# A change to a kernel

A Trainium2 kernel in Tile. Each change is traced through the code before it is run; then its result is given, and at the end why.

## The inputs

From the reference program:

~~~python
D_MODEL = 1024
BATCH = 1
SEQ = 256
DEPTH = 2
N_MIXERS = 2
N_A = (DEPTH + 1) // 2
N_B = DEPTH // 2
SSM_EXPAND = 2
D_INNER = SSM_EXPAND * D_MODEL
SSM_HEAD_DIM = 64
SSM_HEADS = D_INNER // SSM_HEAD_DIM
SSM_GROUPS = 8
SSM_HPG = SSM_HEADS // SSM_GROUPS
SSM_STATE = 128
CONV_K = 4
CONV_DIM = D_INNER + 2 * SSM_GROUPS * SSM_STATE
SSM_IN_DIM = D_INNER + CONV_DIM + SSM_HEADS
NORM_GROUP = D_INNER // SSM_GROUPS
CHUNK = 128
DT_MIN = 0.001
DT_MAX = 0.1
MLA_HEADS = 16
Q_LORA = 384
KV_LORA = 256
QK_NOPE = 64
QK_ROPE = 32
V_DIM = 64
QK_DIM = QK_NOPE + QK_ROPE
MLA_IN_DIM = Q_LORA + KV_LORA + QK_ROPE
ROPE_THETA = 10000.0
Q_BLOCK = 128
D_FF = 2816
EPS = 1e-6
kernel_name = "hybrid_ssd_mla_macaron_trunk"
~~~

The reference program's inputs, by name, type and shape:

~~~text
x: float32 [1, 256, 1024]
positions: int32 [1, 256]
norm_w: float32 [2, 3, 1024]
ffn_w_gate: float32 [2, 2, 1024, 2816]
ffn_w_up: float32 [2, 2, 1024, 2816]
ffn_w_down: float32 [2, 2, 2816, 1024]
ssm_w_in: float32 [1, 1024, 6176]
ssm_conv_w: float32 [1, 4, 4096]
ssm_conv_b: float32 [1, 4096]
ssm_dt_bias: float32 [1, 32]
ssm_a_log: float32 [1, 32]
ssm_d: float32 [1, 32]
ssm_norm_w: float32 [1, 2048]
ssm_w_out: float32 [1, 2048, 1024]
mla_w_in: float32 [1, 1024, 672]
mla_q_a_norm: float32 [1, 384]
mla_kv_a_norm: float32 [1, 256]
mla_w_q_b: float32 [1, 384, 1536]
mla_w_kv_b: float32 [1, 256, 2048]
mla_q_norm: float32 [1, 96]
mla_k_norm: float32 [1, 96]
mla_w_out: float32 [1, 1024, 1024]
~~~

## The kernel

This version passes the check below. Parts that the changes do not touch are left out, as marked.

~~~python
import math
from contextlib import ExitStack
import numpy as np
import concourse.bass as bass
import concourse.tile as tile
from concourse import mybir
from concourse._compat import with_exitstack
F32 = mybir.dt.float32
F32R = mybir.dt.float32r
BF16 = mybir.dt.bfloat16
I32 = mybir.dt.int32
AF = mybir.ActivationFunctionType
ALU = mybir.AluOpType
AX = mybir.AxisListType
PSUM = bass.MemoryType.PSUM
P = 128
T = 256
NB = T // P
D = 1024
KD = D // P
FF = 2816
KF = FF // P
DI = 2048
HD = 64
NH = 32
NG = 8
KC = 4
EPS = 1e-6
QL, KVL, NOPE, ROPE, VD, MH = 384, 256, 64, 32, 64, 16
QK = NOPE + ROPE
UNIT = 8
NARROW = 32
THETA = 10000.0
AHEAD, SPLIT = 4, 5
S_NW, S_CW, S_CB, S_DS, S_SN, S_QA, S_KA = 0, 48, 176, 208, 224, 240, 243
S_DTB, S_AL, S_QN, S_KN, S_QC, S_KC, S_END = 245, 309, 373, 469, 565, 566, 567
C_ID, C_U, C_TM, C_NEG, C_IF, C_END = 0, 128, 256, 384, 512, 528
def unit_sizes():
    def cut(n):
        return [UNIT] * (n // UNIT) + ([n % UNIT] if n % UNIT else [])
    ffn = cut(KF * KD * 2) + cut(KD * KF)
    narrow = [KD * NARROW // P]
    ssm = narrow + [UNIT] * 64
    mla = cut(KD * 5) + narrow + ([8] + [6, 3] * 2 + [8]) * 2 + cut(64)
    before = ffn + ssm + ffn + ffn
    return before + mla + ffn, len(ffn), len(before)
SIZES, SSM0, MLA0 = unit_sizes()
HALVED = KD // 2
POOL_UNITS = [MLA0 + n for n in range(18, 26)]
EARLY = (MLA0 + 6, MLA0 + 11, MLA0 + 12, MLA0 + 17)
EARLY_BC = tuple(SSM0 + n for n in range(1, 5))
class Stream:
    def __init__(self, nc, wpool, src):
        self.nc, self.pool, self.src = nc, wpool, src
        self.sizes = SIZES
        self.offs = [0]
        for n in self.sizes:
            self.offs.append(self.offs[-1] + n * P * P)
        self.raw, self.parts = {}, {}
        self.loaded = self.split = 0
        self.unit, self.pos = 0, 0
        self.tc, self.behind = None, None
        self.limit = len(SIZES)
    def load(self, upto):
        while self.loaded < min(upto, len(self.sizes)):
# ... lines 66 to 70 left out
            t = self.pool.tile([P, UNIT * P], F32, tag="raw", name="raw", bufs=AHEAD)
            src = self.src[self.offs[u] : self.offs[u + 1]].rearrange("(p c) -> p c", p=P)
            for c in self.pieces(u):
                if u < HALVED:
                    next(self.beside)
                self.nc.sync.dma_start(t[:, c], src[:, c])
            self.raw[u] = t
            self.loaded += 1
    def pieces(self, u, count=1):
        n = self.sizes[u] * P
        w = n // (2 if u < HALVED else count)
        return [slice(c, c + w) for c in range(0, n, w)]
    def cut(self, upto):
        while self.split < min(upto, len(self.sizes)):
# ... lines 85 to 89 left out
            self.load(u + 1)
            raw = self.raw.pop(u)
            self.split += 1
            if self.sizes[u] == KD * NARROW // P:
                t = self.pool.tile([P, UNIT * P], F32R, tag="whi", name="whi", bufs=SPLIT)
# ... lines 95 to 102 left out
            hi = self.pool.tile([P, UNIT * P], F32R, tag="whi", name="whi", bufs=SPLIT)
            lo = self.pool.tile([P, UNIT * P], F32R, tag="wlo", name="wlo", bufs=SPLIT)
# ... lines 105 to 107 left out
            for c in self.pieces(u, 4 if u in POOL_UNITS else 1):
                ins = eng.tensor_tensor(
                    out=lo[:, c], in0=raw[:, c], in1=hi[:, c].bitcast(F32), op=ALU.subtract
                )
                if u in POOL_UNITS and self.behind is not None:
                    self.tc.add_manual_dep(
                        ins.ins, self.behind.ins.name,
                        mybir.DependencyInfo(
                            mybir.DependencyClass.Sync, mybir.DependencyReason.DATA
                        ),
                        reason="the port that DVE and Pool share",
                    )
            self.parts[u] = (hi, lo)
    def early(self, pool, u, tags=None):
        n = self.sizes[u] * P
        raw = self.pool.tile([P, UNIT * P], F32, tag="raw", name="raw", bufs=AHEAD)
# ... lines 124 to 126 left out
        if tags is None:
            hi = pool.tile([P, n], F32R, tag=f"hi{u}", name=f"hi{u}", bufs=1)
            lo = pool.tile([P, n], F32R, tag=f"lo{u}", name=f"lo{u}", bufs=1)
        else:
            hi, lo = (
                pool.tile([P, n], F32R, tag=t, name=f"{w}{u}", bufs=b)
                for w, (t, b) in zip(("hi", "lo"), tags)
            )
        self.nc.scalar.copy(hi, raw[:, :n])
        eng = self.nc.gpsimd if tags is None else self.nc.vector
        eng.tensor_tensor(
            out=lo, in0=raw[:, :n], in1=hi.bitcast(F32), op=ALU.subtract
        )
        self.parts[u] = (hi, lo)
    def ahead(self):
        self.load(self.unit + SPLIT)
        self.cut(min(self.unit + SPLIT - 1, self.limit))
    def narrow(self):
        assert self.pos == 0
        self.ahead()
        self.unit += 1
        return self.parts.pop(self.unit - 1)
    def next(self, n=1):
        if self.pos == 0:
            self.ahead()
        hi, lo = self.parts[self.unit]
        s = slice(self.pos * P, (self.pos + n) * P)
        self.pos += n
        assert self.pos <= self.sizes[self.unit]
        if self.pos == self.sizes[self.unit]:
            self.parts.pop(self.unit)
            self.unit, self.pos = self.unit + 1, 0
        return hi[:, s], lo[:, s]
@with_exitstack
def trunk(ctx: ExitStack, tc: tile.TileContext, xt, pos, wts, small, consts, out):
    nc = tc.nc
    cp = ctx.enter_context(tc.tile_pool(name="cp", bufs=1))
    wp = ctx.enter_context(tc.tile_pool(name="wp", bufs=4))
    sp = ctx.enter_context(tc.tile_pool(name="sp", bufs=2))
    dp = ctx.enter_context(tc.tile_pool(name="dp", bufs=1, space=bass.MemoryType.DRAM))
    psa = ctx.enter_context(tc.tile_pool(name="psa", bufs=4, space=PSUM))
    psm = ctx.enter_context(tc.tile_pool(name="psm", bufs=4, space=PSUM))
    sm = cp.tile([P, S_END], F32, name="sm")
    cst = cp.tile([P, C_END], F32, name="cst")
    x = cp.tile([P, KD, T], F32, name="x")
    xp = cp.tile([P, KD, 2, T], F32R, name="xp")
    xh, xl = xp[:, :, 0], xp[:, :, 1]
    ones = cp.tile([P, 1], F32, name="ones")
    nc.gpsimd.memset(ones, 1.0)
    used = cp.tile([P, 1], F32, name="used")
    nc.scalar.copy(used, ones)
    nw = cp.tile([P, KD], F32, name="nw")
    nc.gpsimd.dma_start(nw, small[:, S_NW : S_NW + KD])
    def load_x():
        for d in range(KD):
            yield nc.sync.dma_start(x[:, d], xt[:, d])
    ws = Stream(nc, wp, wts)
    ws.tc = tc
    ws.beside = load_x()
    ws.load(HALVED)
    ident = cst[:, C_ID : C_ID + P]
    mhalf = cp.tile([P, 32], F32, name="mhalf")
    nc.gpsimd.memset(mhalf, -0.5)
    def acc_ps():
        return psa.tile([P, 2 * T], F32, tag="acc", name="acc")
    def misc_ps():
        return psm.tile([P, 2 * T], F32, tag="misc", name="misc")
    def mm3(o, w, h, l, start, stop):
        nc.tensor.matmul(o, w[0], h, start=start, stop=False)
        nc.tensor.matmul(o, w[0], l, start=False, stop=False)
        nc.tensor.matmul(o, w[1], h, start=False, stop=stop)
    def mm2(o, w, hl, start, stop):
        ops = [
            (o, w[0], hl.rearrange("p a t -> p (a t)")),
            (o[:, :T], w[1], hl[:, 0]),
        ]
        for i, (dst, a, b) in enumerate(ops if start else ops[::-1]):
            nc.tensor.matmul(dst, a, b, start=start and i == 0, stop=stop and i == 1)
    def mm_narrow(o, w, k):
        both = w[:, k].rearrange("p a c -> p (a c)")
        nc.tensor.matmul(o[: 2 * NARROW], both, xh[:, k], start=k == 0, stop=False)
        nc.tensor.matmul(o[: 2 * NARROW], both, xl[:, k], start=False, stop=k == KD - 1)
    def mm3t(o, h, l, w, start, stop):
        nc.tensor.matmul(o, h, w[0], start=start, stop=False)
        nc.tensor.matmul(o, l, w[0], start=False, stop=False)
        nc.tensor.matmul(o, h, w[1], start=False, stop=stop)
    def two_part(hi, lo, src):
        nc.scalar.copy(hi, src)
        nc.vector.tensor_tensor(out=lo, in0=src, in1=hi.bitcast(F32), op=ALU.subtract)
    def scaled_parts(hi, lo, src, w):
        nc.scalar.activation(hi, src, AF.Copy, scale=w)
        nc.vector.scalar_tensor_tensor(
            out=lo, in0=src, scalar=w, in1=hi.bitcast(F32), op0=ALU.mult, op1=ALU.subtract
        )
    def add_square(acc, src, first):
        if first:
            nc.gpsimd.tensor_tensor(out=acc, in0=src, in1=src, op=ALU.mult)
            return
        sq = sp.tile([P, T], F32, tag="sq", name="sq")
        nc.gpsimd.tensor_tensor(out=sq, in0=src, in1=src, op=ALU.mult)
        nc.gpsimd.tensor_tensor(out=acc, in0=acc, in1=sq, op=ALU.add)
    def rs_col(acc, n, ps=None, by_act=False):
        ps = misc_ps() if ps is None else ps
        for b in range(NB):
            nc.tensor.matmul(
                ps[:, b : b + 1], acc[:, b * P : (b + 1) * P], ones, start=True, stop=True
            )
        v = sp.tile([P, NB], F32, tag="rsv", name="rsv")
        if by_act:
            nc.scalar.activation(v, ps[:, :NB], AF.Copy, scale=1.0 / n, bias=EPS)
        else:
            nc.vector.tensor_scalar(
                out=v, in0=ps[:, :NB], scalar1=1.0 / n, scalar2=EPS, op0=ALU.mult, op1=ALU.add
            )
        r = sp.tile([P, NB], F32, tag="rsc", name="rsc", bufs=4)
        nc.gpsimd.tensor_tensor(out=r, in0=v, in1=mhalf[:, :NB], op=ALU.pow)
        return r
    def spread(r, ps=None):
        ps = misc_ps() if ps is None else ps
        for b in range(NB):
            nc.tensor.transpose(
                ps[:, b * P : (b + 1) * P], r[:, b : b + 1].broadcast_to([P, P]), ident
            )
        return ps
    tabled = []
    def in_turn(ins):
        if tabled:
            tc.add_manual_dep(
                ins.ins, tabled[-1].ins.name,
                mybir.DependencyInfo(
                    mybir.DependencyClass.NoSync, mybir.DependencyReason.DATA
                ),
                reason="order of tables",
            )
        tabled.append(ins)
    accs = {}
    def use_x(n, d):
        if n is None:
            nc.sync.dma_start(out[:, d], x[:, d])
            return
        w = sm[:, S_NW + n * KD + d : S_NW + n * KD + d + 1] if n else nw[:, d : d + 1]
        scaled_parts(xh[:, d], xl[:, d], x[:, d], w)
        if n == 0:
            return
        if d == 0:
            accs[n] = sp.tile([P, T], F32, tag="xsq", name="xsq")
        add_square(accs[n], x[:, d], d == 0)
    def make_rs(n, half=False):
        ps = spread(rs_col(accs.pop(n), D))
        rs = sp.tile([P, T], F32, tag="rs", name="rs")
        nc.vector.tensor_copy(rs, ps[:, :T])
        if not half:
            return rs, None
        rh = sp.tile([P, T], F32, tag="rh", name="rh", bufs=1)
        nc.scalar.mul(rh, ps[:, :T], 0.5)
        return rs, rh
    def pair(ap, n=2):
        return ap.unsqueeze(1).broadcast_to([P, n, T])
    def wide(ap):
        return ap.rearrange("p (a t) -> p a t", t=T)
    def ffn(n, nxt, early=()):
        early = list(early)
        with tc.tile_pool(name="fp", bufs=2) as fp:
            ap = fp.tile([P, KF, 2, T], F32R, name="ap", bufs=1)
            def both(ps, tag):
                t = fp.tile([P, T], F32, tag=tag, name=tag)
                nc.scalar.copy(t, ps[:, T:])
                nc.vector.tensor_tensor(out=t, in0=ps[:, :T], in1=t, op=ALU.add)
                return t
            def gated(q, pg, pu):
                g = both(pg, "g")
                u = both(pu, "u")
                nc.vector.tensor_tensor(out=g, in0=g, in1=rs, op=ALU.mult)
                s = fp.tile([P, T], F32, tag="s", name="s")
                in_turn(nc.scalar.activation(s, g, AF.Silu))
                nc.vector.tensor_tensor(out=u, in0=u, in1=s, op=ALU.mult)
                two_part(ap[:, q, 0], ap[:, q, 1], u)
            ps = [misc_ps(), acc_ps(), misc_ps(), acc_ps()]
            for k in range(KD):
                for o in ps:
                    mm2(o, ws.next(), xp[:, k], k == 0, k == KD - 1)
            if n == 0:
                nc.sync.dma_start(cst, consts)
                nc.sync.dma_start(sm, small)
                sq = fp.tile([P, KD, T], F32, name="x2", bufs=1)
                for h in (slice(0, 4), slice(4, 8)):
                    nc.scalar.activation(sq[:, h], x[:, h], AF.Square)
                for h in (4, 2, 1):
                    nc.vector.tensor_tensor(
                        out=sq[:, :h], in0=sq[:, :h], in1=sq[:, h : 2 * h], op=ALU.add
                    )
                accs[n] = sq[:, 0]
            rs, rh = make_rs(n, True)
            for j in range(2):
                gated(j, ps[2 * j], ps[2 * j + 1])
            for q in range(2, KF):
                pg, pu = misc_ps(), acc_ps()
                for k in range(KD):
                    mm2(pg, ws.next(), xp[:, k], k == 0, k == KD - 1)
                    mm2(pu, ws.next(), xp[:, k], k == 0, k == KD - 1)
                gated(q, pg, pu)
                if early and q % 4 == 0:
                    ws.early(*early.pop(0))
            assert not early
            for d in range(KD):
                ps = acc_ps()
                y = fp.tile([P, T], F32, tag="y", name="y")
                if d < KD - 1:
                    for k in range(KF):
                        mm2(ps, ws.next(), ap[:, k], k == 0, k == KF - 1)
                    nc.scalar.copy(y, ps[:, T:])
                    nc.vector.tensor_tensor(out=y, in0=ps[:, :T], in1=y, op=ALU.add)
                    nc.vector.tensor_tensor(out=y, in0=y, in1=rh, op=ALU.mult)
                else:
                    for k in range(KF):
                        mm3(ps[:, :T], ws.next(), ap[:, k, 0], ap[:, k, 1], k == 0, k == KF - 1)
                    nc.vector.tensor_tensor(out=y, in0=ps[:, :T], in1=rh, op=ALU.mult)
                nc.vector.tensor_tensor(out=x[:, d], in0=x[:, d], in1=y, op=ALU.add)
                use_x(nxt, d)
    def ssm(n, nxt, sep):
        with tc.tile_pool(name="mp", bufs=2) as mp:
            U = cst[:, C_U : C_U + P]
            ups = [mp.tile([P, 2, KC - 1 + T], F32, name=f"up{i}", bufs=1) for i in range(2)]
            for u in ups:
                nc.gpsimd.memset(u[:, :, : KC - 1], 0.0)
            count = [0]
            def proj(o):
                for k in range(KD):
                    mm3(o, ws.next(), xh[:, k], xl[:, k], k == 0, k == KD - 1)
            def conv(ps, tiles, dst):
                up = ups[count[0] % 2]
                count[0] += 1
                nc.vector.tensor_tensor(
                    out=up[:, :, KC - 1 :], in0=wide(ps), in1=pair(rs), op=ALU.mult
                )
                a = mp.tile([P, 2, T], F32, tag="ca", name="ca")
                b = mp.tile([P, 2, T], F32, tag="cb", name="cb")
                def w(t, k):
                    return sm[:, S_CW + t * KC + k : S_CW + t * KC + k + 1]
                for j, t in enumerate(tiles):
                    nc.scalar.activation(
                        a[:, j], up[:, j, 0:T], AF.Identity,
                        bias=sm[:, S_CB + t : S_CB + t + 1], scale=w(t, 0),
                    )
                    nc.scalar.activation(b[:, j], up[:, j, 1 : 1 + T], AF.Copy, scale=w(t, 1))
                for j in range(2):
                    nc.gpsimd.tensor_tensor(out=a[:, j], in0=a[:, j], in1=b[:, j], op=ALU.add)
                for k in (2, 3):
                    for j, t in enumerate(tiles):
                        nc.vector.scalar_tensor_tensor(
                            out=a[:, j], in0=up[:, j, k : k + T], scalar=w(t, k), in1=a[:, j],
                            op0=ALU.mult, op1=ALU.add,
                        )
                in_turn(nc.scalar.activation(dst, a, AF.Silu))
            st, outs = {}, []
            def proj_ps():
                return misc_ps() if outs else acc_ps()
            def stage_bc(g, pb=None):
                if pb is None:
                    pb = proj_ps()
                    proj(pb[:, :T])
                proj(pb[:, T:])
                bc = mp.tile([P, 2, T], F32, tag="bc", name="bc", bufs=4)
                conv(pb, (16 + g, 24 + g), bc)
                st[g, "bc"] = bc
            pd, pb = acc_ps(), acc_ps()
            wd = ws.narrow()
            for k in range(KD):
                mm_narrow(pd[:, :T], wd, k)
                mm3(pb[:, :T], ws.next(), xh[:, k], xl[:, k], k == 0, k == KD - 1)
            rs, _ = make_rs(n)
            dtr = mp.tile([2 * NH, T], F32, tag="row", name="dtr", bufs=1)
            nc.vector.tensor_tensor(
                out=dtr, in0=pd[: 2 * NH, :T], in1=rs[: 2 * NH], op=ALU.mult
            )
            stage_bc(0, pb)
            def small_tile(name, w=2 * NH):
                return mp.tile([P, w], F32, name=name, bufs=1)
            ps = misc_ps()
            for b in range(NB):
                nc.tensor.transpose(
                    ps[:, b * 2 * NH : (b + 1) * 2 * NH], dtr[:, b * P : (b + 1) * P],
                    ident[: 2 * NH, : 2 * NH],
# ... lines 410 to 448 left out
            def sums():
                ps = misc_ps()
                ones_p = ones.broadcast_to([P, P])
                nc.tensor.matmul(ps[:, : 2 * NH], U, dta, start=True, stop=False)
                nc.tensor.matmul(ps[:, NH : 2 * NH], ones_p, dta[:, :NH], start=False, stop=True)
                bias = small_tile("bias")
                nc.vector.tensor_scalar_mul(bias, ps[:, : 2 * NH], -1.0)
                ps = misc_ps()
                nc.tensor.matmul(ps[:NH, :P], dta[:, :NH], U, start=True, stop=True)
                nc.tensor.matmul(ps[:NH, P:T], dta[:, NH:], U, start=True, stop=False)
                nc.tensor.matmul(ps[:NH, P:T], dta[:, :NH], ones_p, start=False, stop=True)
                ac = mp.tile([NH, T], F32, tag="row", name="ac", bufs=1)
                nc.scalar.copy(ac, ps[:NH, :T])
                acd = dp.tile([NH, T], F32, name="acd")
                nc.sync.dma_start(acd, ac)
                return bias, acd
            def stage_a(g):
                bc = st.pop((g, "bc"))
                ps = misc_ps()
                nc.tensor.matmul(ps[:, :T], bc[:, 0, :P], bc[:, 1], start=True, stop=True)
                nc.tensor.matmul(
                    ps[:, T : T + P], bc[:, 0, P:], bc[:, 1, P:], start=True, stop=True
                )
                cb = mp.tile([P, 3 * P], F32, tag="cbm", name="cbm")
                nc.scalar.copy(cb, ps[:, : 3 * P])
                acb = sep.tile([P, 4, T], F32, tag="acb", name="acb", bufs=2)
                nc.sync.dma_start(
                    acb, acd[4 * g : 4 * g + 4].unsqueeze(0).broadcast_to([P, 4, T])
                )
                mask = cst[:, C_TM : C_TM + P].unsqueeze(1).broadcast_to([P, 4, P])
                acm = mp.tile([P, 4, P], F32, tag="acm", name="acm")
                nc.vector.tensor_tensor(
                    out=acb[:, :, :P], in0=acb[:, :, :P], in1=mask, op=ALU.add
                )
                nc.vector.tensor_tensor(out=acm, in0=acb[:, :, P:], in1=mask, op=ALU.add)
                ms = []
                for hp in range(2):
                    dec = sep.tile([P, 2, 3 * P], F32, tag="dec", name="dec", bufs=6)
                    for j in range(2):
                        h = 4 * g + 2 * hp + j
                        in_turn(nc.scalar.activation(
                            dec[:, j, :T], acb[:, 2 * hp + j], AF.Exp, bias=bias[:, h : h + 1]
                        ))
                        in_turn(nc.scalar.activation(
                            dec[:, j, T:], acm[:, 2 * hp + j], AF.Exp,
                            bias=bias[:, NH + h : NH + h + 1],
                        ))
                    nc.vector.tensor_tensor(
                        out=dec, in0=dec,
                        in1=cb.unsqueeze(1).broadcast_to([P, 2, 3 * P]),
                        op=ALU.mult,
                    )
                    ms.append(dec)
                st[g, "m"] = ms
            def stage_t(g):
                xs = st[g, "x"]
                ps = misc_ps()
                for b in range(NB):
                    for j in range(2):
                        nc.tensor.transpose(
                            ps[:, (2 * b + j) * P : (2 * b + j + 1) * P],
                            xs[:, j, b * P : (b + 1) * P], ident,
                        )
                xd = mp.tile([P, NB, 4, HD], F32, tag="xd", name="xd")
                nc.vector.tensor_tensor(
                    out=xd, in0=ps.rearrange("p (b h c) -> p b h c", b=NB, h=4),
                    in1=dt.rearrange("p (b h) -> p b h", b=NB)[:, :, 4 * g : 4 * g + 4]
                    .unsqueeze(3).broadcast_to([P, NB, 4, HD]),
                    op=ALU.mult,
                )
                st[g, "xd"] = xd
            def stage_y(g):
                xs, zs, xd, ms = (st.pop((g, k)) for k in ("x", "z", "xd", "m"))
                ps = misc_ps()
                for hp in range(2):
                    for j in range(2):
                        o = ps[j * HD : (j + 1) * HD, hp * T : (hp + 1) * T]
                        nc.tensor.matmul(
                            o, xd[:, 0, 2 * hp + j], ms[hp][:, j, :T], start=True, stop=False
                        )
                        nc.tensor.matmul(
                            o[:, P:], xd[:, 1, 2 * hp + j], ms[hp][:, j, T:],
                            start=False, stop=True,
                        )
                y = mp.tile([P, 2, T], F32, tag="tmp", name="y", bufs=3)
                for j in range(2):
                    t = 2 * g + j
                    nc.vector.scalar_tensor_tensor(
                        out=y[:, j], in0=xs[:, j], scalar=sm[:, S_DS + t : S_DS + t + 1],
                        in1=ps[:, j * T : (j + 1) * T], op0=ALU.mult, op1=ALU.add,
                    )
                gt = mp.tile([P, 2, T], F32, tag="gt", name="gt")
                sq = mp.tile([P, 2, T], F32, tag="tmp", name="sq2", bufs=3)
                for j in range(2):
                    nc.gpsimd.tensor_tensor(
                        out=gt[:, j], in0=y[:, j], in1=zs[:, j], op=ALU.mult
                    )
                nc.scalar.activation(sq, gt, AF.Square)
                nc.gpsimd.tensor_tensor(out=sq[:, 0], in0=sq[:, 0], in1=sq[:, 1], op=ALU.add)
                st[g, "g"], st[g, "q"] = gt, sq[:, 0]
            def stage_n(g, ps=None):
                st[g, "r"] = rs_col(st.pop((g, "q")), 2 * P, ps, True)
            def stage_o(g, ps=None):
                gt = st.pop((g, "g"))
                ps = spread(st.pop((g, "r")), ps)
                gn = mp.tile([P, 2, T], F32, tag="tmp", name="gn", bufs=3)
                for j in range(2):
                    t = 2 * g + j
                    nc.vector.scalar_tensor_tensor(
                        out=gn[:, j], in0=gt[:, j], scalar=sm[:, S_SN + t : S_SN + t + 1],
                        in1=ps[:, :T], op0=ALU.mult, op1=ALU.mult,
                    )
                yh = mp.tile([P, 2, T], F32R, tag="yh", name="yh", bufs=3)
                yl = mp.tile([P, 2, T], F32R, tag="yl", name="yl", bufs=3)
                two_part(yh, yl, gn)
                st[g, "y"] = yh, yl
            def stage_out(g, d0=0, d1=KD):
                yh, yl = st[g, "y"]
                if not outs:
                    outs.extend(acc_ps() for _ in range(KD // 2))
                for d in range(d0, d1):
                    o = outs[d // 2][:, d % 2 * T : (d % 2 + 1) * T]
                    for k in range(2):
                        mm3(
                            o, ws.next(), yh[:, k], yl[:, k],
                            g == 0 and d % 2 == 0 and k == 0,
                            g == NG - 1 and d % 2 == 1 and k == 1,
                        )
                    if g == NG - 1 and d % 2 == 1:
                        both = x[:, d - 1 : d + 1]
                        nc.vector.tensor_tensor(
                            out=both, in0=both, in1=wide(outs[d // 2]), op=ALU.add
                        )
                        use_x(nxt, d - 1)
                        use_x(nxt, d)
            def stage_x(g):
                px = proj_ps()
                proj(px[:, :T])
                proj(px[:, T:])
                xs = mp.tile([P, 2, T], F32, tag="xs", name="xs", bufs=3)
                conv(px, (2 * g, 2 * g + 1), xs)
                st[g, "x"] = xs
            def stage_z(g):
                pz = proj_ps()
                proj(pz[:, :T])
                proj(pz[:, T:])
                zt = mp.tile([P, 2, T], F32, tag="tmp", name="zt", bufs=3)
                nc.vector.tensor_tensor(out=zt, in0=wide(pz), in1=pair(rs), op=ALU.mult)
                zs = mp.tile([P, 2, T], F32, tag="zs", name="zs", bufs=3)
                in_turn(nc.scalar.activation(zs, zt, AF.Silu))
                st[g, "z"] = zs
            def stage_on(g):
                ps = misc_ps()
                if g > 2:
                    stage_o(g - 3, ps)
                stage_n(g - 2, ps[:, T:])
            stage_bc(1)
            last = NG - 1
            for g in range(NG):
                stage_x(g)
                if g == 0:
                    bias, acd = sums()
                if g > 1:
                    stage_on(g)
                stage_z(g)
                if g:
                    stage_y(g - 1)
                stage_a(g)
                if g + 2 < NG:
                    stage_bc(g + 2)
                if g == last:
                    break
                stage_t(g)
                if g > 2:
                    stage_out(g - 3)
            with tc.manual_schedule(engines={mybir.EngineType.PE}):
                stage_out(last - 3, 0, 3)
                stage_t(last)
                stage_out(last - 3, 3, 5)
                stage_on(last + 1)
                stage_out(last - 3, 5, 8)
                stage_y(last)
                stage_out(last - 2, 0, 4)
                stage_o(last - 1)
                stage_out(last - 2, 4, 8)
                stage_n(last)
                stage_out(last - 1, 0, 3)
                stage_o(last)
                stage_out(last - 1, 3, 8)
                stage_out(last)
    def angles():
        pi_ = cp.tile([P, NB], I32, name="pi_")
        nc.gpsimd.dma_start(pi_, pos)
        pt = cp.tile([P, NB], F32, name="pt")
        nc.vector.tensor_copy(pt, pi_)
        ang = cp.tile([P, NB, 16], F32, name="ang")
        for b in range(NB):
            nc.vector.tensor_scalar_mul(ang[:, b], cst[:, C_IF : C_IF + 16], pt[:, b : b + 1])
        tn = cp.tile([P, NB, 16], F32, name="tn")
        big = 1.5 * 2.0**23
        nc.vector.tensor_scalar(
            out=tn, in0=ang, scalar1=1.0 / (2 * math.pi), scalar2=big,
            op0=ALU.mult, op1=ALU.add,
        )
        nc.vector.tensor_scalar_add(tn, tn, -big)
        c1 = 6.28125
        c2 = float(np.float32(np.round((2 * math.pi - c1) * 2**21) / 2**21))
        c3 = 2 * math.pi - c1 - c2
        for c in (c1, c2, c3):
            nc.vector.scalar_tensor_tensor(
                out=ang, in0=tn, scalar=-c, in1=ang, op0=ALU.mult, op1=ALU.add
            )
        lim = float(np.nextafter(np.float32(math.pi), np.float32(0)))
        nc.vector.tensor_scalar(
            out=ang, in0=ang, scalar1=lim, scalar2=-lim, op0=ALU.min, op1=ALU.max
        )
        sn = cp.tile([P, NB, 16], F32, name="sn")
        cs = cp.tile([P, NB, 16], F32, name="cs")
        nc.scalar.activation(sn, ang, AF.Sin)
        nc.scalar.activation(cs, ang, AF.Sin, scale=0.5)
        nc.vector.scalar_tensor_tensor(
            out=cs, in0=cs, scalar=-2.0, in1=cs, op0=ALU.mult, op1=ALU.mult
        )
        nc.vector.tensor_scalar_add(cs, cs, 1.0)
        def gained(name, w):
            out = []
            for j, (tab, o) in enumerate(((cs, 0), (sn, 16), (cs, 16), (sn, 0))):
                t = cp.tile([P, NB, 16], F32, name=f"{name}{j}")
                nc.gpsimd.tensor_tensor(
                    out=t, in0=tab, in1=w[:, o : o + 16].unsqueeze(1).broadcast_to([P, NB, 16]),
                    op=ALU.mult,
                )
                out.append(t)
            return out
# ... lines 683 to 686 left out
    def mla(n, nxt, ep):
        with tc.tile_pool(name="lp", bufs=2) as lp:
            def one(name, shape, dt=F32):
                return lp.tile(shape, dt, name=name, bufs=1)
# ... lines 691 to 708 left out
            def latent(i, ps):
                lat = lp.tile([P, T], F32, tag="lat", name="lat", bufs=3)
                nc.vector.tensor_tensor(out=lat, in0=ps, in1=rs, op=ALU.mult)
                c = S_QA + i if i < 3 else S_KA + i - 3
                scaled_parts(lh[:, i], ll[:, i], lat, sm[:, c : c + 1])
                key = "q" if i < 3 else "kv"
                if i in (0, 3):
                    accs[key] = sp.tile([P, T], F32, tag="xsq", name="xsq")
                add_square(accs[key], lat, i in (0, 3))
            def proj():
                ps = acc_ps()
                for k in range(KD):
                    mm3(ps[:, :T], ws.next(), xh[:, k], xl[:, k], k == 0, k == KD - 1)
                return ps
            p3, p4 = acc_ps(), acc_ps()
            for k in range(KD):
                a = (xh[:, k], xl[:, k], k == 0, k == KD - 1)
                mm3(p3[:, :T], ws.next(), *a)
                mm3(p4[:, :T], ws.next(), *a)
            rs, _ = make_rs(n)
            latent(3, p3[:, :T])
            latent(4, p4[:, :T])
            latent(0, proj()[:, :T])
            latent(1, proj()[:, :T])
            rkv = rs_col(accs.pop("kv"), KVL)
            latent(2, proj()[:, :T])
            pr_ = acc_ps()
            wr = ws.narrow()
            for k in range(KD):
                mm_narrow(pr_[:, :T], wr, k)
# ... lines 739 to 763 left out
            def rope(dst, src, nh, tabs):
                a, b = src[:, :, :, :16], src[:, :, :, 16:]
                ts = []
                for j, (part, tab) in enumerate(zip((a, b, b, a), tabs)):
                    t = lp.tile([P, NB, 8, 16], F32, tag=f"ro{j}", name="ro", bufs=1)[:, :, :nh]
# ... lines 769 to 779 left out
            def keys(i, ss):
                w = [ws.next(4), ws.next(4)]
                for b in range(NB):
                    ps = acc_ps()
# ... lines 784 to 789 left out
                    sq = lp.tile([P, 8, NOPE], F32, tag="ksq", name="ksq")
                    nc.scalar.activation(sq, wide_ps, AF.Square, scale=rkv[:, b : b + 1])
                    nc.vector.tensor_reduce(out=ss[:, b, :8], in_=sq, axis=AX.X, op=ALU.add)
            def queries(c, ss, o0, nq):
                w = [ws.next(3) for _ in range(3)]
                for b in range(NB):
                    ps = acc_ps()
# ... lines 797 to 804 left out
                    sq = lp.tile([P, 4, QK], F32, tag="qsq", name="qsq")
                    nc.scalar.activation(sq, wide_ps, AF.Square, scale=rq[:, b : b + 1])
                    for o, (c0, c1) in enumerate(((0, NOPE), (NOPE, QK))):
                        s0 = o0 + o * nq
                        nc.vector.tensor_reduce(
                            out=ss[:, b, s0 : s0 + 4], in_=sq[:, :, c0:c1], axis=AX.X,
                            op=ALU.add,
                        )
            def normed(name, ss, hk, hq):
# ... lines 814 to 820 left out
                def scaled(s0, a):
                    return nc.vector.tensor_tensor(
                        out=a, in0=a,
                        in1=r[:, :, s0 : s0 + a.shape[2]].unsqueeze(3)
                        .broadcast_to(list(a.shape)),
                        op=ALU.mult,
                    )
# ... lines 828 to 832 left out
                yield first
                ws.behind = scaled(nk, qc[:, :, q0:q1, :NOPE])
                yield ws.behind
            def values_of(i):
                w = [ws.next(4), ws.next(4)]
                for b in range(NB):
                    ps = acc_ps()
                    t = slice(b * P, (b + 1) * P)
                    for k in range(2):
                        mm3t(ps, lh[:, 3 + k, t], ll[:, 3 + k, t], w[k], k == 0, k == 1)
                    nc.scalar.activation(
                        vt[:, b, i * 512 : (i + 1) * 512], ps, AF.Copy, scale=rkv[:, b : b + 1]
                    )
            def to_heads(dst, src, h0, w=None):
                ps = misc_ps()
                for h in range(2):
                    for b in range(NB):
                        o = (2 * h + b) * P
                        nc.tensor.transpose(ps[:QK, o : o + P], src[:, b, h0 + h], ident)
                wide_ps = ps[:QK].rearrange("p (h t) -> p h t", h=2)
                if w is None:
                    nc.scalar.copy(dst, wide_ps)
                else:
                    nc.scalar.activation(dst, wide_ps, AF.Copy, scale=w)
            rq = rs_col(accs.pop("q"), QL)
            ps = misc_ps()
            for b in range(NB):
                nc.tensor.transpose(
                    ps[:, b * 2 * ROPE : (b + 1) * 2 * ROPE], kr0[:, b * P : (b + 1) * P],
                    ident[: 2 * ROPE, : 2 * ROPE],
# ... lines 863 to 886 left out
            values_of(0)
            ws.limit = MLA0 + 18
            steps = normed("c", ss[2], (8, 16), (8, 16))
            def second(h):
# ... lines 891 to 895 left out
                if 0 < h < 5:
                    step = next(steps)
                    if h > 1:
                        tc.add_manual_dep(
                            step.ins, done[h - 2].ins.name,
                            mybir.DependencyInfo(
                                mybir.DependencyClass.NoSync, mybir.DependencyReason.DATA
                            ),
                            reason="order of VectorE",
                        )
                if h == 5:
                    ws.limit = len(SIZES)
                    ws.cut(MLA0 + 21)
            def scores(h, qT, kT):
                ps = misc_ps()
                i = h % 2
                nc.tensor.matmul(ps[:, :T], qT[:, i, P:], kT[:, i], start=True, stop=False)
                nc.tensor.matmul(
                    ps[:, T : T + P], qT[:, i, :P], kT[:, i, :P], start=False, stop=False
                )
                nc.tensor.matmul(ps[:, P : T + P], idb, neg.rearrange("p a c -> p (a c)"), start=False, stop=True)
                mx = lp.tile([P, NB], F32, tag="mx", name="mx", bufs=4)
                sums = lp.tile([P, NB], F32, tag="sums", name="sums", bufs=4)
                pr = lp.tile([P, 3 * P], F32, tag="pr", name="pr", bufs=4)
                for b, sl in ((0, slice(T, 3 * P)), (1, slice(0, T))):
                    nc.vector.tensor_reduce(
                        out=mx[:, b : b + 1], in_=ps[:, sl], axis=AX.X, op=ALU.max, negate=True
                    )
                    nc.scalar.activation(
# ... lines 925 to 928 left out
                for b, sl in ((0, slice(T, 3 * P)), (1, slice(0, T))):
                    last = nc.vector.tensor_scalar_mul(pr[:, sl], pr[:, sl], sums[:, b : b + 1])
                return pr, last
            def turned(pr):
                ps = misc_ps()
                for i, o in enumerate((1, 2, 0)):
                    nc.tensor.transpose(
                        ps[:, o * P : (o + 1) * P], pr[:, i * P : (i + 1) * P], ident
                    )
                pT = lp.tile([P, 3 * P], F32, tag="pT", name="pT", bufs=4)
                nc.vector.tensor_copy(pT, ps[:, : 3 * P])
                return pT
            heads = []
            def values(i, pT):
                ps = acc_ps()
                for c, b, q in ((slice(0, T), 0, slice(0, T)), (slice(P, T), 1, slice(T, 3 * P))):
                    for j in range(2):
                        h = 2 * i + j
                        nc.tensor.matmul(
                            ps[j * VD : (j + 1) * VD, c], vt[:, b, h * VD : (h + 1) * VD],
                            pT[j][:, q], start=b == 0, stop=b == 1,
                        )
                if i % 4 == 0:
                    u = (EARLY[0], EARLY[2])[i // 4]
                    heads.append([
                        ep.tile([P, 4, T], F32R, tag=f"{n}{u}", name=f"o{n}", bufs=1)
# ... lines 955 to 958 left out
            def out_half(i, d):
                ps = acc_ps()
                for k in range(4):
                    oh, ol = heads[i]
                    mm3(ps[:, :T], ws.next(), oh[:, k], ol[:, k], k == 0, k == 3)
                nc.vector.tensor_tensor(out=x[:, d], in0=x[:, d], in1=ps[:, :T], op=ALU.add)
                if i == 1:
                    use_x(nxt, d)
            qTs, prs, pTs, done = {}, {}, {}, {}
            def turn_heads(h):
                kT = lp.tile([QK, 2, T], F32, tag="kT", name="kT", bufs=2)
                to_heads(kT, kc, h, wc)
                qT = lp.tile([QK, 2, T], F32, tag="qT", name="qT", bufs=2)
                to_heads(qT, qc, h)
                qTs[h // 2] = qT, kT
            turn_heads(0)
            for h in range(MH + 4):
# ... lines 976 to 979 left out
                if 0 <= h - 2 < MH:
                    pTs[h - 2] = turned(prs.pop(h - 2))
                if 0 <= h - 4 < MH and h % 2:
                    values((h - 5) // 2, [pTs.pop(h - 5), pTs.pop(h - 4)])
                second(h)
                if 0 <= h - 12 < KD:
# ... lines 986 to 988 left out
    ps = misc_ps()
    for i in range(10):
        nc.tensor.matmul(
            ps[:, :P], ones.broadcast_to([P, P]), ones.broadcast_to([P, P]), start=True, stop=True
        )
    for d in range(KD):
# ... lines 995 to 999 left out
    for i, (f, n) in enumerate(plan):
        nxt = n + 1 if i + 1 < len(plan) else None
        if i == 0:
            sep = early.enter_context(tc.tile_pool(name="sep", bufs=1))
# ... lines 1004 to 1009 left out
        elif i == 3:
            ep = early.enter_context(tc.tile_pool(name="ep", bufs=1))
# ... lines 1012 to 1019 left out
def tiles_of(w):
    k, m = w.shape
    return w.reshape(k // P, P, m // P, P).transpose(0, 2, 1, 3)
def packed_weights(a):
    seq = []
    def add(ts):
        seq.append(np.ascontiguousarray(ts.reshape(-1, P, P)))
    def ffn(i, j):
        g, u = tiles_of(a["ffn_w_gate"][i, j]), tiles_of(a["ffn_w_up"][i, j])
        gu = np.stack([g, u])
        add(gu[:, :, :2].transpose(1, 2, 0, 3, 4))
        add(gu[:, :, 2:].transpose(2, 1, 0, 3, 4))
        add(tiles_of(a["ffn_w_down"][i, j]).transpose(1, 0, 2, 3))
    def by_column(w):
        add(tiles_of(w).transpose(1, 0, 2, 3))
    def by_pair(w0, w1):
        add(np.stack([tiles_of(w0)[:, 0], tiles_of(w1)[:, 0]], 1))
    def narrow(w):
        w = w.reshape(KD, P, NARROW).transpose(1, 0, 2).reshape(P, KD * NARROW)
        add(w.reshape(P, -1, P).transpose(1, 0, 2))
# ... lines 1040 to 1043 left out
    def bc(g):
        by_column(wb[:, P * g : P * g + P])
        by_column(wc[:, P * g : P * g + P])
    def out(g):
        by_column(a["ssm_w_out"][0][256 * g : 256 * g + 256])
# ... lines 1049 to 1078 left out
    tiles = np.concatenate(seq)
# ... lines 1080 to 1088 left out
def packed_small(a):
    def cols(v):
        return v.reshape(-1, P).T
    def rows(v):
        return np.broadcast_to(v.reshape(1, -1), (P, v.size))
    def headed(v):
        return np.concatenate([v, v[: P - v.size]]).reshape(P, 1)
    conv = a["ssm_conv_w"][0].reshape(KC, 32, P).transpose(2, 1, 0).reshape(P, 32 * KC)
    parts = [
# ... lines 1098 to 1100 left out
        rows(np.tile(a["ssm_dt_bias"][0], 2)), rows(np.tile(a["ssm_a_log"][0], 2)),
# ... lines 1102 to 1107 left out
def constants():
    i = np.arange(P)
    upper = (i[:, None] <= i[None, :]).astype(np.float32)
    out = np.zeros((P, C_END), np.float32)
    out[:, C_ID : C_ID + P] = np.eye(P)
    out[:, C_U : C_U + P] = upper
    out[:, C_TM : C_TM + P] = np.where(i[:, None] > i[None, :], -1e30, 0.0)
    out[:, C_NEG : C_NEG + P] = np.where(i[None, :] > i[:, None], -1e30, 0.0)
    inv = 1.0 / (THETA ** (np.arange(0, ROPE, 2, dtype=np.float32) / np.float32(ROPE)))
    out[:, C_IF : C_IF + 16] = inv.astype(np.float32)[None]
    return out
def kernel(**inputs):
# ... lines 1120 to 1129 left out
    }
    nc = bacc.Bacc("TRN2", target_bir_lowering=False, num_devices=1)
    args = [
        nc.dram_tensor(n, v.shape, mybir.dt.from_np(v.dtype), kind="ExternalInput").ap()
        for n, v in arrays.items()
    ]
    args.append(nc.dram_tensor("out", (P, KD, T), F32, kind="ExternalOutput").ap())
    with tile.TileContext(nc, schedule_with_timeline_sim=True) as tc:
        trunk(tc, *args)
    r = run_bass_kernel_spmd(nc, [arrays], core_ids=[0])
# ... lines 1140 to 1142 left out
~~~

## The check

Each version is built for the chip and then run in the instruction-level simulator with its race detector on. The run must end, and the outputs must be finite and agree with the reference within bounds. A version can fail by a data race, a semaphore race, a deadlock, NaN or inf, wrong values, a read of memory that it has not written, or a refusal by the build. The simulator fills memory that was never written with NaN and refuses most reads of bytes that still belong to an earlier tile. Tile gives a tile its slot at its first write; tiles of one tag take their slots in the order in which the code first writes them, while other ready work may be reordered; a deadlock over slots is found when the kernel is built.

## Change 1, to the kernel above

~~~diff
--- before.py
+++ after.py
@@ -194,7 +194,7 @@
     def mm3(o, w, h, l, start, stop):
         nc.tensor.matmul(o, w[0], h, start=start, stop=False)
         nc.tensor.matmul(o, w[0], l, start=False, stop=False)
-        nc.tensor.matmul(o, w[1], h, start=False, stop=stop)
+        return nc.tensor.matmul(o, w[1], h, start=False, stop=stop)
     def mm2(o, w, hl, start, stop):
         ops = [
             (o, w[0], hl.rearrange("p a t -> p (a t)")),
@@ -225,12 +225,22 @@
         sq = sp.tile([P, T], F32, tag="sq", name="sq")
         nc.gpsimd.tensor_tensor(out=sq, in0=src, in1=src, op=ALU.mult)
         nc.gpsimd.tensor_tensor(out=acc, in0=acc, in1=sq, op=ALU.add)
-    def rs_col(acc, n, ps=None, by_act=False):
+    def not_ahead(ins, of):
+        if of is not None:
+            tc.add_manual_dep(
+                ins.ins, of.ins.name,
+                mybir.DependencyInfo(
+                    mybir.DependencyClass.NoSync, mybir.DependencyReason.DATA
+                ),
+                reason="order of TensorE",
+            )
+    def rs_col(acc, n, ps=None, by_act=False, behind=None):
         ps = misc_ps() if ps is None else ps
         for b in range(NB):
-            nc.tensor.matmul(
+            ins = nc.tensor.matmul(
                 ps[:, b : b + 1], acc[:, b * P : (b + 1) * P], ones, start=True, stop=True
             )
+            not_ahead(ins, behind)
         v = sp.tile([P, NB], F32, tag="rsv", name="rsv")
         if by_act:
             nc.scalar.activation(v, ps[:, :NB], AF.Copy, scale=1.0 / n, bias=EPS)
@@ -241,12 +251,13 @@
         r = sp.tile([P, NB], F32, tag="rsc", name="rsc", bufs=4)
         nc.gpsimd.tensor_tensor(out=r, in0=v, in1=mhalf[:, :NB], op=ALU.pow)
         return r
-    def spread(r, ps=None):
+    def spread(r, ps=None, behind=None):
         ps = misc_ps() if ps is None else ps
         for b in range(NB):
-            nc.tensor.transpose(
+            ins = nc.tensor.transpose(
                 ps[:, b * P : (b + 1) * P], r[:, b : b + 1].broadcast_to([P, P]), ident
             )
+            not_ahead(ins, behind)
         return ps
     tabled = []
     def in_turn(ins):
@@ -350,9 +361,10 @@
             for u in ups:
                 nc.gpsimd.memset(u[:, :, : KC - 1], 0.0)
             count = [0]
+            newest = [None]
             def proj(o):
                 for k in range(KD):
-                    mm3(o, ws.next(), xh[:, k], xl[:, k], k == 0, k == KD - 1)
+                    newest[0] = mm3(o, ws.next(), xh[:, k], xl[:, k], k == 0, k == KD - 1)
             def conv(ps, tiles, dst):
                 up = ups[count[0] % 2]
                 count[0] += 1
@@ -538,7 +550,7 @@
                         in1=ps[:, j * T : (j + 1) * T], op0=ALU.mult, op1=ALU.add,
                     )
                 gt = mp.tile([P, 2, T], F32, tag="gt", name="gt")
-                sq = mp.tile([P, 2, T], F32, tag="tmp", name="sq2", bufs=3)
+                sq = mp.tile([P, 2, T], F32, tag="sq2", name="sq2")
                 for j in range(2):
                     nc.gpsimd.tensor_tensor(
                         out=gt[:, j], in0=y[:, j], in1=zs[:, j], op=ALU.mult
@@ -547,10 +559,10 @@
                 nc.gpsimd.tensor_tensor(out=sq[:, 0], in0=sq[:, 0], in1=sq[:, 1], op=ALU.add)
                 st[g, "g"], st[g, "q"] = gt, sq[:, 0]
             def stage_n(g, ps=None):
-                st[g, "r"] = rs_col(st.pop((g, "q")), 2 * P, ps, True)
+                st[g, "r"] = rs_col(st.pop((g, "q")), 2 * P, ps, True, newest[0])
             def stage_o(g, ps=None):
                 gt = st.pop((g, "g"))
-                ps = spread(st.pop((g, "r")), ps)
+                ps = spread(st.pop((g, "r")), ps, newest[0])
                 gn = mp.tile([P, 2, T], F32, tag="tmp", name="gn", bufs=3)
                 for j in range(2):
                     t = 2 * g + j
@@ -608,9 +620,9 @@
                 stage_x(g)
                 if g == 0:
                     bias, acd = sums()
+                stage_z(g)
                 if g > 1:
                     stage_on(g)
-                stage_z(g)
                 if g:
                     stage_y(g - 1)
                 stage_a(g)
@@ -624,10 +636,9 @@
             with tc.manual_schedule(engines={mybir.EngineType.PE}):
                 stage_out(last - 3, 0, 3)
                 stage_t(last)
-                stage_out(last - 3, 3, 5)
+                stage_out(last - 3, 3, 8)
+                stage_y(last)
                 stage_on(last + 1)
-                stage_out(last - 3, 5, 8)
-                stage_y(last)
                 stage_out(last - 2, 0, 4)
                 stage_o(last - 1)
                 stage_out(last - 2, 4, 8)
~~~

### Trace

1. Hunks, in order.
 - `mm3` returns its third matmul; no memory changes.
 - `not_ahead` is added. `rs_col` gets `behind`, which adds NoSync edges for its two matmuls.
 - `spread` gets the same for its two transposes.
 - `newest = [None]`; `proj` stores the last `mm3` result there.
 - `sq2` leaves tag "tmp" (bufs=3) for its own tag "sq2" in `mp` (default bufs=2).
 - `stage_n` and `stage_o` pass `newest[0]`.
 - In the loop, `stage_z(g)` now precedes `stage_on(g)`.
 - In the manual tail, `stage_out(last - 3, 3, 8)` is one call, then `stage_y(last)`, then `stage_on(last + 1)`.

2. Names and arguments. `rs_col(st.pop((g, "q")), 2 * P, ps, True, newest[0])` binds acc, n, ps, by_act, behind in that order. `spread(r, ps, newest[0])` matches too. Other callers (`make_rs`, MLA) leave `behind=None`, and `if of is not None` closes them. `newest[0]` is set by `stage_bc(0, pb)`, whose `proj(pb[:, T:])` runs before any `stage_n`. The fields `ins.ins` and `of.ins.name` are the form already used in `in_turn`, here on matmul and transpose results. Both ends of each edge are TensorE instructions.

3. Can the new edges form a cycle? Each goes from an earlier `proj` matmul to a later statistic. At g=2, `newest` is the last matmul of `stage_z(2)`. It needs weights, `xh`/`xl` and a PSUM slot. If no outs exist that slot is acc; otherwise it is misc. `stage_on(2)` takes its misc tile after it in code order, so `pz` does not wait for it. From g=4 on, `pz` is misc. The four misc tiles before it are `px(g)`, that of `stage_t(g-1)`, `bc(g+1)` and `stage_a(g-1)`. Each is released by a copy, multiply or convolution that does not need `stage_on(g)`. In the tail `newest` is from `stage_z(7)`, already behind. No cycle there.

4. Weight order. `ws.next` is consumed by x, z, bc and out. `stage_on` and `stage_y` consume nothing. The loop still runs x, z, bc, out. The tail gives out(4) columns 0..2 then 3..7, then out(5) 0..3 and 4..7, as before. The packed sequence still matches; the host side is untouched.

5. State keys. For g=7 the loop runs x7, z7, on(7) (o4, n5), y6, a7, then breaks. Tail: out4, t7, out4, y7, on(8) (o5 and n6), out5, o6, out5, n7, out6, o7, out6, out7. `st[5,"r"]` comes from n5, and `st[6,"q"]` from y6. `st[6,"r"]` comes from n6 before o6, and `st[7,"q"]` from y7 before n7. `stage_y(7)` pops x, z, xd, m: x7, z7, t7, a7 have all run. `st[5,"y"]` is set by o5 before out5. Every key exists.

6. Tag "gt", two slots. In the loop, y(g-1) comes after o(g-3): at g=3, o0 reads gt0, then y2 writes gt2 over it. In the tail this order flips: gt7 is first written in y7 while gt5 and gt6 are live, and gt5's last reader is `gn` in o5, written later. Is that a deadlock? gt7's Pool multiply waits for gt5's release. That needs the VectorE `gn(5)`, which needs the TensorE `spread(r5)`. In the forced TensorE order, the y7 matmuls come before that spread, but they read `xd` and `ms`, never gt7. r5 was made by n5 at g=7. VectorE's y7 operations read `ps` and xs7, and gn5 can follow them. So gt5 is released without gt7.

7. Does a slot of another tag tie gn5 to gt7? "tmp" has three slots. Its order is zt7, gn4, y6, y7, gn5, gn6, gn7. With gn5 live, only y7 need be held, since zt7 goes by Silu, gn4 by `two_part`, and y6 by gt6, whose slot was gt4's, released by o4. Here the tag move matters: an sq7 between y7 and gn5 in "tmp" would have to be written first, while needing gt7, which needs gn5, a loop. The new line `tag="sq2"` takes it out of that order. Closed by that line.

8. Tag "sq2", two slots. Loop: at g=2, n0 reads sq0, then y1 writes sq1; at g=3, n1 comes before y2. Tail: y7 writes sq7 while sq6 awaits n6; sq5 was released by n5 at g=7. So sq6 and sq7 fill two slots, and n6 does not need sq7. n7 reads sq7 after Square(gt7) and the Pool add. Fine.

9. In-order engines around gt7. If Pool holds at the gt7 multiply, the next Pool work is sq7's add and n6's `pow`. gn5 needs neither. If ScalarE holds at Square(gt7), the copies for yh5 wait, and gn5 still does not need them. TensorE then stalls at out5 only until gn5, gt7, Square and the yh5 copy go through. It is a delay that resolves even with queues in code order.

10. Other rings. yh/yl have three slots: yh5 reuses yh2, whose out2 was at g=5; yh6 reuses yh3, out3 at g=6; yh7 reuses yh4, out4 before y7. zs and xs, three slots: z(g) came before y(g-1) already, so the peak is unchanged. rsc has four slots: r5, r6, r7 fit.

11. "tmp" in the loop: zt(g), gn(g-3), y(g-1). zt5 is freed by Silu in the `in_turn` chain, whose predecessors are silu x5, the Silu of bc(6) and the exps of a4. Those exps need dec slots, six of them at two per group: dec(4) reuses dec(1), read in y1 at g=2. No link back to zt5. The chain's sequence is unchanged, because `stage_on` has no tabled member.

12. PSUM. Tail misc order: t7, y7, on8, o6, n7, o7. on8 can use z7's slot, freed by zt7. y7's tile is freed by its VectorE reads, with no link to gt7. In on8 the transposes write columns 0..255 and the n6 matmuls columns 256 and 257 of one bank with start=True. The Trainium skill's PSUM page says start clears bits and not data, and nothing in that bank is accumulating, so the transposed values survive. The outs banks are separate tiles, and their start and stop rule is unchanged.

13. Space. "sq2" adds 2 × 2 × 256 × 4 = 4096 bytes per partition. Visible tiles in this phase: cp about 31 KB, wp 57344, sp about 7.4 KB, mp about 72 KB with the new tag. For sep, acb and dec, if the eight slots also hold early units, 32768. That is about 200 KB in thousands, against the roughly 212992 bytes of the SBUF page. The hidden small tiles leave this unproven, but it is not within 5 KiB on what shows.

14. Weighing. No data hazard appears, since Tile tracks the accesses and only NoSync order edges are added. The riskiest new access is the write of gt7 while gt5 still waits for o5. It closes because `spread(r5)` and `gn` need nothing from y7's Pool or ScalarE work, and `tag="sq2"` removes the one slot order that would join them. What remains is the unseen part of the space sum and the hidden setup of `sep`. The forecast is that the version builds, ends and gives the same values.

Verdict before the run: it passes the check (chance of passing: 86 in 100).

### Result

The version passed the check.

## Why change 1 passed

A near version deadlocked:

~~~text
DeadlockException: Deadlock detected!
Tile whi_4737 (needed by I-4739, InstTensorCopy from kernel.py::107) is waiting for a slot of tag 'whi' (without tag= or offset=, a tile's tag is its name) of pool 'wp' (bufs=5); all of that tag's slots are held by whi_4467, whi_4559, whi_4596, whi_4660, whi_4700.
Tile raw_4856 (needed by I-4857, InstDMACopy from kernel.py::76) is waiting for a slot of tag 'raw' (without tag= or offset=, a tile's tag is its name) of pool 'wp' (bufs=4); all of that tag's slots are held by raw_4698, raw_4735, raw_4775, raw_4805.
[cut]
~~~

From that version to this one:

~~~diff
--- before.py
+++ after.py
@@ -551,5 +551,5 @@
                     )
                 gt = mp.tile([P, 2, T], F32, tag="gt", name="gt")
-                sq = mp.tile([P, 2, T], F32, tag="tmp", name="sq2", bufs=3)
+                sq = mp.tile([P, 2, T], F32, tag="sq2", name="sq2")
                 for j in range(2):
                     nc.gpsimd.tensor_tensor(
~~~

The weak place is the tail, where `stage_y(last)` now stands before `stage_on(last + 1)`. Tag "gt" has two slots, so gt7 waits until gt5 is released, and gt5's last reader is the `gn` multiply of `stage_o(5)` inside `stage_on(8)`.

In the near version `sq` of `stage_y(7)` has tag "tmp", so its first write comes before gn5's in that tag. The cycle is: sq7's Square needs gt7, gt7 needs gt5's slot, gt5 needs gn5, and gn5 may not take a "tmp" slot before sq7. The deciding rule is the check's text: tiles of one tag are first written in the order in which the code writes them.

`tag="sq2"` takes sq7 out of that order. "tmp" then runs y7, gn5. gn5 needs only the spread of r5, made by `stage_n(5)` at g=7, and a slot freed by an older tile.

The near version's message is cut. It names only 'whi' and 'raw', both full: the weight stream backed up, likely because TensorE's forced order stops at `stage_out(last - 2, 0, 4)`, which needs yh5 from gn5. It prints neither "gt" nor "tmp", so that link is read from the code. The kernel before the change kept `sq` in "tmp" safely because `stage_on(last + 1)` preceded `stage_y(last)`.

On a chip. No chip run of this version is shown, and a pass in the simulator leaves that open.

The trace in hindsight. The forecast was right. Steps 6 and 7 decided it: they found gt7 waiting on gn5 and named the loop that an sq7 in "tmp" would close.

Step 3 is false in "The four misc tiles before it are `px(g)`, that of `stage_t(g-1)`, `bc(g+1)` and `stage_a(g-1)`" from g=4 on. At g=4 bc(5) still took an acc tile, and at g=7 no bc(8) exists; y(g-2)'s tile is the fourth in both.

Step 12 is false in "on8 can use z7's slot": the misc tiles run z7, on7, y6, a7, t7, y7, on8, so the one four back is y6's. Neither changes the finding.

The space doubt of step 13, resting on left-out tiles, is settled by the build.

To carry over. When a stage is moved ahead of the stage that releases its slot in one tag, check whether the two stages also share a second tag in which the moved stage's tile comes first and depends on that slot.
